# A change to a kernel

A Trainium2 kernel in Tile. Each change is traced through the code before it is run; then its result is given, and at the end why.

## The inputs

From the reference program:

~~~python
D_MODEL = 1024
BATCH = 1
SEQ = 1024
DEPTH = 1
HEAD_DIM = 64
ATTN_GROUPS = ((128, 1), (512, 4), (2048, 16))
N_GROUPS = len(ATTN_GROUPS)
ATTN_HEADS_PER_GROUP = 4
ATTN_GROUP_WIDTH = ATTN_HEADS_PER_GROUP * HEAD_DIM
Q_BLOCK = 128
ROPE_THETA = 10000.0
RWKV_HEADS = 8
RWKV_WIDTH = RWKV_HEADS * HEAD_DIM
DECAY_LORA = 32
ICLR_LORA = 32
GATE_LORA = 96
RWKV_GN_EPS = 64e-5
D_FF = 4 * D_MODEL
PLE_DIM = 256
NORM_EPS = 1e-6
ATTN_QKV_COLS = 3 * N_GROUPS * ATTN_GROUP_WIDTH
RWKV_SPLITS = (RWKV_WIDTH, 2 * RWKV_WIDTH, 3 * RWKV_WIDTH,
               3 * RWKV_WIDTH + DECAY_LORA, 3 * RWKV_WIDTH + DECAY_LORA + ICLR_LORA)
RWKV_COLS = 3 * RWKV_WIDTH + DECAY_LORA + ICLR_LORA + GATE_LORA
GATE_COLS = 2 * D_MODEL
IN_COLS = ATTN_QKV_COLS + RWKV_COLS + GATE_COLS
kernel_name = 'hybrid_dilated_attn_rwkv7_gated_block'
~~~

The reference program's inputs, by name, type and shape:

~~~text
x: float32 [1, 1024, 1024]
p: float32 [1, 1, 1024, 256]
mix_pre_norm: float32 [1, 1024]
w_in: float32 [1, 1024, 6048]
rwkv_mu: float32 [1, 1696]
rwkv_w0: float32 [1, 512]
rwkv_w2: float32 [1, 32, 512]
rwkv_a0: float32 [1, 512]
rwkv_a2: float32 [1, 32, 512]
rwkv_g2: float32 [1, 96, 512]
rwkv_k_k: float32 [1, 512]
rwkv_k_a: float32 [1, 512]
rwkv_r_k: float32 [1, 8, 64]
rwkv_ln_w: float32 [1, 512]
rwkv_ln_b: float32 [1, 512]
w_attn_up: float32 [1, 256, 1024]
w_rwkv_up: float32 [1, 512, 1024]
w_out: float32 [1, 1024, 1024]
mix_post_norm: float32 [1, 1024]
ffn_pre_norm: float32 [1, 1024]
w_ff_in: float32 [1, 1024, 4096]
w_ff_out: float32 [1, 4096, 1024]
ffn_post_norm: float32 [1, 1024]
w_ple: float32 [1, 256, 1024]
w_ple_gate: float32 [1, 1024, 1024]
ple_post_norm: float32 [1, 1024]
~~~

## The kernel

This version passes the check below. Parts that the changes do not touch are left out, as marked.

~~~python
import math
from contextlib import ExitStack
import numpy as np
import concourse.bass as bass
import concourse.tile as tile
from concourse import mybir
from concourse._compat import with_exitstack
F32 = mybir.dt.float32
F32R = mybir.dt.float32r
AF = mybir.ActivationFunctionType
OP = mybir.AluOpType
PSUM = bass.MemoryType.PSUM
DRAM = bass.MemoryType.DRAM
D = 1024
T = 1024
KT = D // 128
HD = 64
DILS = (1, 4, 16)
CH = 64
NCH = T // CH
RW = 512
NU = RW // 128
FF = 4096
EPS = 1e-6
GN_EPS = 64e-5
# ... lines 26 to 33 stand in the diff
@with_exitstack
def layer(ctx: ExitStack, tc: tile.TileContext, x, pT, wz, wup, w_out, wff1, w_ff2, w_ple, w_pleg,
          lora, prm, gains, cst, rope, out):
    nc = tc.nc
    V, S, G, PE, SY = nc.vector, nc.scalar, nc.gpsimd, nc.tensor, nc.sync
    const = ctx.enter_context(tc.tile_pool(name="const", bufs=1))
# ... lines 40 to 47 stand in the diff
    eps = cs[:, C_EPS:C_EPS + 1]
    omu = const.tile([128, 14], F32, name="omu")
    V.tensor_scalar(omu, pr[:, 0:14], -1.0, 1.0, op0=OP.mult, op1=OP.add)
    oka = const.tile([128, NU], F32, name="oka")
    V.tensor_scalar(oka, pr[:, P_KA:P_KA + NU], -1.0, 1.0, op0=OP.mult, op1=OP.add)
# ... lines 53 to 60 stand in the diff
        hi = wpool.tile([128, 1024], F32R, name="wh")
        S.activation(hi[:, :n], raw[:, :n], AF.Copy)
        lo = wpool.tile([128, 1024], F32R, name="wl")
        G.tensor_tensor(lo[:, :n], raw[:, :n], hi[:, :n], OP.subtract)
        return hi, lo
    def mm3(ps, pairs):
        n = len(pairs)
        for i, (ah, al, bh, bl) in enumerate(pairs):
            PE.matmul(ps, ah, bh, start=i == 0, stop=False)
            PE.matmul(ps, ah, bl, start=False, stop=False)
            PE.matmul(ps, al, bh, start=False, stop=i == n - 1)
    def rstd_of(ss, name):
        r = small.tile([128, 1], F32, name=name)
        S.activation(r, ss, AF.Sqrt, bias=eps, scale=1.0 / D)
# ... lines 75 to 84 left out
    psum = ctx.enter_context(tc.tile_pool(name="ps", bufs=1, space=PSUM))
    ust = ExitStack()
    upool = ust.enter_context(tc.tile_pool(name="u", bufs=1, side="right"))
    uT = [[upool.tile([128, KT, 512], F32R, name=f"u{p}{h}") for h in range(2)] for p in "hl"]
    with tc.tile_pool(name="xin", bufs=2) as xp:
        g0 = xp.tile([128, D], F32, name="g0", bufs=1)
        SY.dma_start(g0, gains[0:1, :].to_broadcast([128, D]))
        for i in range(8):
            xt = xp.tile([128, D], F32, name="xt", bufs=3)
            SY.dma_start(xt, x[i * 128:(i + 1) * 128, :])
            jk = xp.tile([128, D], F32, name="jk")
            ss = small.tile([128, 1], F32, name="ss")
            S.activation(jk, xt, AF.Square, accum_out=ss)
            r = rstd_of(ss, "rs")
            V.scalar_tensor_tensor(jk, xt, r, g0, op0=OP.mult, op1=OP.mult)
# ... lines 100 to 122 stand in the diff
        for h in range(2):
            ps = psum.tile([128, 512], F32, name="z", tag="z", bufs=3)
            mm3(ps[:m], [(hi[:, k * 128:k * 128 + m], lo[:, k * 128:k * 128 + m],
                          uT[0][h][:, k, :], uT[1][h][:, k, :]) for k in range(KT)])
            res.append(ps)
        return res
    def shifted(wi, dst, mu, om, m=128):
        ps = zmm(wi, m)
        for h in range(2):
            S.activation(dst[:m, h * 512:(h + 1) * 512], ps[h][:m], AF.Copy, scale=om[:m])
        V.scalar_tensor_tensor(dst[:m, 1:513], ps[0][:m], mu[:m], dst[:m, 1:513],
                               op0=OP.mult, op1=OP.add)
        V.scalar_tensor_tensor(dst[:m, 513:1024], ps[1][:m, 0:511], mu[:m], dst[:m, 513:1024],
                               op0=OP.mult, op1=OP.add)
    gate_n = [0]
    def gates(n):
        for _ in range(n):
            j = gate_n[0]
            if j == 16:
                return
# ... lines 143 to 157 stand in the diff
        for n, nm, pc in ((0, "r", P_MUR), (1, "k", P_MUK), (2, "v", P_MUV)):
            t = rtile([128, T], nm, nm)
            shifted(2 + 3 * w + n, t, pr[:, pc + w:pc + w + 1], omu[:, pc + w:pc + w + 1])
            t3.append(t)
# ... lines 162 to 201 stand in the diff
        S.activation(tmp, k, AF.Square, scale=pc(P_KK))
        S.activation(En, Ep, AF.Exp, scale=DECAY)
# ... lines 204 to 210 stand in the diff
        S.activation(rnf, rnf, AF.Sqrt)
# ... lines 212 to 222 stand in the diff
        V.tensor_tensor(AR[:, :, 64:128], c3(r), c3(Ep), OP.mult)
        G.tensor_tensor(kk, kk, a, OP.mult)
        V.tensor_tensor(BK[:, :, 0:64], c3(kk), c3(En), OP.mult)
# ... lines 226 to 247 stand in the diff
            for i in range(4):
# ... lines 249 to 314 stand in the diff
            zs = small.tile([64, 2, 64], F32, name="zs", bufs=2)
# ... lines 316 to 322 stand in the diff
                for h in range(2):
                    hp = slice(64 * h, 64 * h + 64)
                    PE.matmul(s3[hp, :], BT[:, c, hp], UV[:, c, hp], start=True, stop=True)
            if c % 8 == 0:
# ... lines 327 to 395 stand in the diff
        cosS = rope_sb[:, 0, :]
        sinS = rope_sb[:, 1, :]
        base = 14 + (g * 2 + hp) * 3
# ... lines 399 to 410 stand in the diff
            G.tensor_tensor(sw, sw, sinS, OP.mult)
            V.tensor_tensor(z, z, sw, OP.add)
            qk.append(z)
        q, k = qk
        vt = rtile([128, T], "v", "v")
        ps = zmm(base + 2)
# ... lines 417 to 431 stand in the diff
                sps = [psum.tile([128, 2, 256], F32, name="sc", tag=f"m{h}") for h in range(2)]
            first = b % (L // 128) == 0 if L >= 128 else True
            nk = 1 if first else 2
            msk = bdm if g == 2 else (band[:, 128:256] if first else band)
            n = nk * 128
# ... lines 437 to 440 left out
            for h in range(2):
                hs = slice(64 * h, 64 * h + 64)
# ... lines 443 to 446 left out
            nm = small.tile([128, 2], F32, name="nm")
# ... lines 448 to 451 left out
            tp = psum.tile([128, 4, 128], F32, name="pt", tag=f"s{1 + b % 2}")
# ... lines 453 to 462 left out
            if b % 4 == 0:
                po = psum.tile([128, 4, 128], F32, name="po", tag="s3")
            for h in range(2):
                hs = slice(64 * h, 64 * h + 64)
                for j in range(nk):
                    PE.matmul(po[:, b % 4, hs], P[:, 2 * h + j, :], vk[:, k0 // 128 + j, hs],
                              start=j == 0, stop=j == nk - 1)
# ... lines 470 to 476 stand in the diff
    def reorder(src, g, to_group):
# ... lines 478 to 490 stand in the diff
        rw2 = rtile([4, T], "row2", "a")
# ... lines 492 to 511 stand in the diff
        else:
            V.tensor_copy(den, t2)
        wgt.append(wg)
    V.reciprocal(den, den)
    for g in range(3):
        V.tensor_tensor(wgt[g], wgt[g], den, OP.mult)
        cg = reorder(wgt[g], g, 1)
        d = DILS[g]
        for hp in range(2):
# ... lines 521 to 525 left out
            for b in range(2):
# ... lines 527 to 532 left out
                else:
                    dst = OA[hp].rearrange("p (i r) -> p r i", r=d)[:, b * (d // 2):(b + 1) * (d // 2), :]
                    V.tensor_tensor(dst, dst, ps.rearrange("p (r i) -> p r i", i=L), OP.add)
    ust.close()
    mg = ctx.enter_context(tc.tile_pool(name="mg", bufs=1, side="right", reuse_waits="tile"))
    mT = [[mg.tile([128, KT, 512], F32R, name=f"mt{p}{h}", tag=f"mt{p}{h}") for h in range(2)]
          for p in "hl"]
    oaT = []
    for hp in range(2):
        hi = rtile([128, T], "oah", ("r", "Ep")[hp], F32R)
        lo = rtile([128, T], "oal", ("k", "En")[hp], F32R)
        S.activation(hi, OA[hp], AF.Copy)
        V.tensor_tensor(lo, OA[hp], hi, OP.subtract)
        oaT.append((hi, lo))
    orT = []
# ... lines 548 to 559 stand in the diff
    zi = [0]
    def bank(tags=("s1", "s2", "s3")):
        zi[0] += 1
        return psum.tile([128, 512], F32, name="bk", tag=tags[zi[0] % len(tags)])
    def zbank():
        return psum.tile([128, 512], F32, name="z", tag="z", bufs=3)
    for j in range(8):
        hi, lo = wload(wup[j], 768)
        ga = rtile([128, T], "ga", ("a", "tmp")[j % 2])
# ... lines 569 to 572 left out
        for h in range(2):
            hs = slice(h * 512, h * 512 + 512)
# ... lines 575 to 580 left out
            S.activation(mT[0][h][:, j, :], ga[:, hs], AF.Copy)
            V.tensor_tensor(mT[1][h][:, j, :], ga[:, hs], mT[0][h][:, j, :], OP.subtract)
    def load_half(src, kt, c, hi, lo):
        raw = wpool.tile([128, 1024], F32, name="wr")
        r3 = raw.rearrange("p (k c) -> p k c", k=2)
        SY.dma_start(r3, src[kt * 128:(kt + 2) * 128, c * 512:(c + 1) * 512].rearrange(
            "(k p) c -> p k c", p=128))
        S.activation(hi, r3, AF.Copy)
        G.tensor_tensor(lo, r3, hi, OP.subtract)
# ... lines 590 to 604 stand in the diff
        res = []
        for i in range(4):
            load_half(w_out, 2 * i, c, k2(pcs[i]), k2(pcs[4 + i]))
            for k in range(2):
                res.append((k2(pcs[i])[:, k, :], k2(pcs[4 + i])[:, k, :]))
        return res
    full = slice(0, 1024)
    half = (slice(0, 512), slice(512, 1024))
    wo0 = wo_half(0, GA)
    ss0 = const.tile([128, 8], F32, name="ss0")
    y0 = [rtile([128, 2, 512], "y0", t) for t in ("r", "k", "Ep", "En")]
    for i in range(8):
        if i == 1:
            wo1 = wo_half(1, GB)
        h, ts = i // 4, slice((i % 4) * 128, (i % 4) * 128 + 128)
# ... lines 620 to 626 stand in the diff
    SY.dma_start(gm, gains[1:2, :].to_broadcast([128, D]))
    SY.dma_start(gf, gains[2:3, :].to_broadcast([128, D]))
    pc0 = pieces(GA, "f0", F32R)
    fT = [[None, None], [None, None]]
# ... lines 631 to 655 left out
    def ss2(srcs, name, jks):
# ... lines 657 to 659 left out
        ss = small.tile([128, 1], F32, name="ss")
        V.tensor_tensor(ss, sc[:, 0:1], sc[:, 1:2], OP.add)
        return rstd_of(ss, name)
    for i in range(8):
        h, ts = i // 4, slice((i % 4) * 128, (i % 4) * 128 + 128)
        if i == 4:
            for p in range(2):
                fT[p][1] = mg.tile([128, KT, 512], F32R, name=f"f1{p}", tag=f"mt{'hl'[p]}0")
        xt = rtile([128, D], "xt", ("tmp", "Y")[i % 2])
# ... lines 669 to 676 stand in the diff
        r = rstd_of(ss, "rs")
        for c, y in ((1, ps), (0, y0[i // 2][:, i % 2])):
            V.scalar_tensor_tensor(hh[c], y, r, gm[:, half[c]], op0=OP.mult, op1=OP.mult)
            V.tensor_tensor(hh[c], hh[c], xt[:, half[c]], OP.add)
            SY.dma_start(h_scr[i][:, half[c]], hh[c])
        r = ss2(hh, "rs", [xt[:, half[0]], xt[:, half[1]]])
        for c in range(2):
# ... lines 684 to 690 stand in the diff
    w2 = pieces(GB, "w2", F32R)
    w2h, w2l = w2[0:4], w2[4:8]
    NG = FF // 512
    def wsplit(src, outs):
        raw = wpool.tile([128, 1024], F32, name="wr")
        SY.dma_start(raw, src)
        for hi, lo, sl in outs:
# ... lines 698 to 704 stand in the diff
            for h in range(2):
                ps = zbank()
# ... lines 707 to 713 stand in the diff
                V.tensor_tensor(h1[1][:, j, h, :], f2, h1[0][:, j, h, :], OP.subtract)
        for k in range(4):
            wsplit(w_ff2[(4 * g + k) * 128:(4 * g + k + 1) * 128, :], [(w2h[k], w2l[k], full)])
        for i in range(8):
            h, ts = i // 4, slice((i % 4) * 128, (i % 4) * 128 + 128)
            for c in range(2):
                ps = bank()
                mm3(ps, [(h1[0][:, k, h, ts], h1[1][:, k, h, ts], w2h[k][:, half[c]], w2l[k][:, half[c]])
# ... lines 722 to 726 left out
    pg = pieces(GA, "wpg", F32R)
# ... lines 728 to 734 left out
    sgr = mg.tile([128, 4, D], F32, name="sgr", tag="mth1")
    jkr = mg.tile([128, 4, D], F32, name="jkr", tag="mtl1")
    g4 = jkr[:, 0]
    SY.dma_start(g4, gains[4:5, :].to_broadcast([128, D]))
    for k in range(2):
        wsplit(pT[k * 128:(k + 1) * 128, :], [(pTs[0][k], pTs[1][k], full)])
        wsplit(w_ple[k * 128:(k + 1) * 128, :], [(wpe[0][k], wpe[1][k], full)])
    h2T = {}
    def finish(i):
# ... lines 744 to 750 stand in the diff
        hi = wpool.tile([128, KT, 128], F32R, name="wh")
        lo = wpool.tile([128, KT, 128], F32R, name="wl")
        put_T(a, hi, lo, 0)
        h2T[i] = (hi, lo)
    def gate_mm(i):
        hi, lo = h2T[i]
        for c in range(2):
            ps = zbank()
            mm3(ps, [(hi[:, k, :], lo[:, k, :], wpg[0][c][:, k, slice(None)], wpg[1][c][:, k, slice(None)])
# ... lines 760 to 774 left out
        V.scalar_tensor_tensor(sg, sg, r, g4, op0=OP.mult, op1=OP.mult)
# ... lines 776 to 788 left out
def _constants():
# ... lines 790 to 806 left out
    rope = np.empty((3, 2, 128, T), np.float32)
    for g, d in enumerate(DILS):
        order = np.arange(T).reshape(T // d, d).T.reshape(-1)
        rope[g, 0] = np.tile(cos[:, order], (4, 1))
        rope[g, 1] = np.tile(np.concatenate([-sin[:, order], sin[:, order]]), (2, 1))
    return c, rope
def _tiles(w, cols):
    k, n = w.shape[0] // 128, w.shape[1] // 128
    return np.ascontiguousarray(w.reshape(k, 128, n, 128).transpose(2, 1, 0, 3).reshape(n, 128, k * 128))
def _layout(inp):
    g = {k: np.asarray(v) for k, v in inp.items()}
# ... lines 818 to 825 stand in the diff
    for gi in range(3):
        for hp in range(2):
            for n in range(3):
                o = n * 768 + gi * 256 + hp * 128
                parts.append(wa[:, o:o + 128])
    for j in range(8):
        parts.append(wg[:, j * 128:j * 128 + 128])
# ... lines 833 to 843 stand in the diff
        "x": g["x"][0],
        "pT": np.ascontiguousarray(g["p"][0, 0].T),
        "wz": _tiles(np.concatenate(parts, 1), 48),
        "wup": _tiles(np.concatenate([g["w_attn_up"][0], g["w_rwkv_up"][0]], 0), 8),
        "w_out": g["w_out"][0],
        "wff1": _tiles(g["w_ff_in"][0], 32),
# ... lines 850 to 856 stand in the diff
        "cst": cst,
        "rope": rope,
    }
def kernel(**inputs):
# ... lines 861 to 866 left out
    for name in _INS:
        a = np.ascontiguousarray(lay[name])
        arrays[f"in_{name}_dram"] = a
        args.append(nc.dram_tensor(f"in_{name}_dram", a.shape, mybir.dt.from_np(a.dtype),
                                   kind="ExternalInput").ap())
    args.append(nc.dram_tensor("out_0_dram", (T, D), F32, kind="ExternalOutput").ap())
# ... lines 873 to 876 left out
~~~

## The check

Each version is built for the chip and then run in the instruction-level simulator with its race detector on. The run must end, and the outputs must be finite and agree with the reference within bounds. A version can fail by a data race, a semaphore race, a deadlock, NaN or inf, wrong values, a read of memory that it has not written, or a refusal by the build. The simulator fills memory that was never written with NaN and refuses most reads of bytes that still belong to an earlier tile. Tile gives a tile its slot at its first write; tiles of one tag take their slots in the order in which the code first writes them, while other ready work may be reordered; a deadlock over slots is found when the kernel is built.

## Change 1, to the kernel above

~~~diff
--- before.py
+++ after.py
@@ -26,8 +26,8 @@
 DECAY = math.exp(-0.5)
 SCALE = HD ** -0.5
 NEG = -1e30
-C_ID, C_MASK, C_BAND, C_BD, C_BLK, C_RST, C_EPS, C_GN = 0, 128, 256, 512, 640, 642, 706, 707
-N_CST = 708
+C_ID, C_MASK, C_BLK, C_RST, C_EPS, C_GN, C_BAND, C_BD = 0, 128, 256, 258, 322, 323, 324, 580
+N_CS0, N_CST = 324, 708
 P_MUR, P_MUK, P_MUV, P_MUX, P_W0, P_A0, P_KK, P_KA, P_RK, P_LW, P_LB = (
     0, 4, 8, 12, 14, 18, 22, 26, 30, 34, 38)
 N_PRM = 42
@@ -40,8 +40,8 @@
     small = ctx.enter_context(tc.tile_pool(name="small", bufs=4))
     wpool = ctx.enter_context(tc.tile_pool(name="w", bufs=2))
     dram = ctx.enter_context(tc.tile_pool(name="dram", bufs=1, space=DRAM))
-    cs = const.tile([128, N_CST], F32, name="cs")
-    SY.dma_start(cs, cst)
+    cs = const.tile([128, N_CS0], F32, name="cs")
+    SY.dma_start(cs, cst[:, 0:N_CS0])
     pr = const.tile([128, N_PRM], F32, name="pr")
     SY.dma_start(pr, prm)
     ident = cs[:, C_ID:C_ID + 128]
@@ -53,8 +53,8 @@
     o_scr = [dram.tile([128, T], F32, name=f"oscr{w}") for w in range(NU)]
     g_scr = [dram.tile([128, T], F32, name=f"gscr{j}") for j in range(16)]
     h_scr = [dram.tile([128, D], F32, name=f"hscr{i}") for i in range(8)]
-    m_scr = [dram.tile([64, CH // 2, CH // 2], F32, name=f"mscr{w}") for w in range(NU)]
-    t_scr = [dram.tile([3, 32, CH // 2, CH // 2], F32, name=f"tscr{w}") for w in range(NU)]
+    sa_scr = [dram.tile([128, T], F32, name=f"sascr{w}") for w in range(2 * NU)]
+    og_scr = [dram.tile([128, T], F32, name=f"ogscr{w}") for w in range(NU)]
     def wload(src, n=1024):
         raw = wpool.tile([128, 1024], F32, name="wr")
         SY.dma_start(raw[:, :n], src)
@@ -100,23 +100,19 @@
             to_T(jk, psum, f"m{i % 2}", uT[0][i // 4], uT[1][i // 4], i % 4)
     rt = ctx.enter_context(tc.tile_pool(name="rt", bufs=1, reuse_waits="tile"))
     pre = {}
-    for nm, shp in (("BT", [128, NCH, 128]), ("AM0", [128, 2, 4, 128]), ("AM1", [128, 2, 4, 128]),
-                    ("AM2", [128, 2, 4, 128]), ("AM3", [128, 2, 4, 128]), ("xwa", [128, T]),
-                    ("xg", [128, T]), ("AR", [128, NCH, 128]), ("BK", [128, NCH, 128]),
-                    ("UV", [128, NCH, 128]), ("v", [128, T]), ("r", [128, T]), ("k", [128, T]),
-                    ("Ep", [128, T]), ("En", [128, T]), ("a", [128, T]), ("kk", [128, T]),
-                    ("tmp", [128, T]), ("Y", [128, T])):
-        pre[nm] = rt.tile(shp, F32, name=nm, tag=nm, bufs=2 if nm == "v" else 1)
+    for nm, n in (("BT", 2048), ("TA0", 2048), ("TA1", 2048), ("AM", 2048), ("AR0", 2048),
+                  ("AR1", 2048), ("BK", 2048), ("UV", 2048), ("v", 1024), ("r", 1024), ("k", 1024),
+                  ("Ep", 1024), ("En", 1024), ("a", 1024), ("kk", 1024), ("tmp", 1024), ("Y", 1024),
+                  ("gst", 512), ("ex", 512), ("px", 512), ("pg", 512)):
+        pre[nm] = n
+    TAGN = dict(pre)
+    BUFS = {"v": 2, "gst": 2}
     def rtile(shape, name, tag, dt=F32):
-        t = pre.pop(tag, None)
-        if t is not None and list(t.shape) == list(shape):
-            return t
-        return rt.tile(shape, dt, name=name, tag=tag, bufs=2 if tag == "v" else 1)
-    w2a2 = rt.tile([64, RW], F32, name="w2a2")
-    SY.dma_start(w2a2[0:32], lora[0:32])
-    SY.dma_start(w2a2[32:64], lora[32:64])
-    g2 = rt.tile([96, RW], F32, name="g2")
-    SY.dma_start(g2, lora[64:160])
+        n = 1
+        for d in shape[1:]:
+            n *= d
+        assert n <= TAGN[tag], (shape, tag)
+        return rt.tile(shape, dt, name=name, tag=tag, bufs=BUFS.get(tag, 1))
     def zmm(wi, m=128):
         hi, lo = wload(wz[wi])
         res = []
@@ -143,15 +139,57 @@
             gate_n[0] += 1
             ps = zmm(32 + j)
             for h in range(2):
-                st = rt.tile([128, 512], F32, name="gst", bufs=2)
+                st = rtile([128, 512], "gst", "gst")
                 S.activation(st, ps[h], AF.Copy)
                 SY.dma_start(g_scr[j][:, h * 512:(h + 1) * 512], st)
-    xwa = rtile([128, T], "xwa", "xwa")
-    shifted(0, xwa, pr[:, P_MUX:P_MUX + 1], omu[:, P_MUX:P_MUX + 1], 64)
-    S.activation(xwa[0:32], xwa[0:32], AF.Tanh)
-    xg = rtile([128, T], "xg", "xg")
-    shifted(1, xg, pr[:, P_MUX + 1:P_MUX + 2], omu[:, P_MUX + 1:P_MUX + 2], 96)
+    wst = rtile([128, RW], "wst", "ex")
+    SY.dma_start(wst, lora[0:128])
+    wsh = rtile([128, RW], "wsh", "px", F32R)
+    V.tensor_copy(wsh, wst)
+    V.tensor_tensor(wsh[64:96], wst[64:96], wsh[64:96], OP.subtract)
+    a2l = rtile([128, RW], "a2l", "pg", F32R)
+    V.tensor_tensor(a2l[96:128], wst[96:128], wsh[96:128], OP.subtract)
+    g2 = rtile([128, 3, RW], "g2", "BK")
+    g2r = rtile([128, 2, RW], "g2r", "UV", F32R)
+    SY.dma_start(g2[0:96, 0], lora[128:224])
+    V.tensor_copy(g2r[0:96, 0], g2[0:96, 0])
+    V.tensor_tensor(g2r[0:96, 1], g2[0:96, 0], g2r[0:96, 0], OP.subtract)
+    xw = rtile([128, T], "xw", "tmp")
+    shifted(0, xw, pr[:, P_MUX:P_MUX + 1], omu[:, P_MUX:P_MUX + 1])
+    S.activation(xw[0:96], xw[0:96], AF.Tanh)
+    xwh = rtile([128, T], "xwh", "Y", F32R)
+    S.activation(xwh, xw, AF.Copy)
+    V.tensor_tensor(xwh[32:64], xw[32:64], xwh[32:64], OP.subtract)
+    xg = rtile([128, T], "xg", "Ep")
+    shifted(1, xg, pr[:, P_MUX + 1:P_MUX + 2], omu[:, P_MUX + 1:P_MUX + 2])
     S.activation(xg[0:96], xg[0:96], AF.Sigmoid)
+    xgh = rtile([128, T], "xgh", "kk", F32R)
+    xgl = rtile([128, T], "xgl", "BT", F32R)
+    S.activation(xgh, xg, AF.Copy)
+    V.tensor_tensor(xgl[0:96], xg[0:96], xgh[0:96], OP.subtract)
+    V.tensor_tensor(xgh[96:128], xg[96:128], xgh[96:128], OP.subtract)
+    for w in range(NU):
+        sl = slice(w * 128, w * 128 + 128)
+        for n in range(3):
+            dst = (sa_scr[2 * w], sa_scr[2 * w + 1], og_scr[w])[n]
+            for h in range(2):
+                hs = slice(h * 512, h * 512 + 512)
+                ps = psum.tile([128, 512], F32, name="lo", tag=("m0", "m1", "s1")[n])
+                if n == 0:
+                    PE.matmul(ps, wsh[0:96, sl], xwh[0:96, hs], start=True, stop=True)
+                elif n == 1:
+                    PE.matmul(ps, wsh[96:128, sl], xwh[96:128, hs], start=True, stop=False)
+                    PE.matmul(ps, wsh[96:128, sl], xgh[96:128, hs], start=False, stop=False)
+                    PE.matmul(ps, a2l[96:128, sl], xwh[96:128, hs], start=False, stop=True)
+                else:
+                    mm3(ps, [(g2r[0:96, 0, sl], g2r[0:96, 1, sl], xgh[0:96, hs], xgl[0:96, hs])])
+                st = rtile([128, 512], "lst", ("AR1", "TA0", "TA1")[n])
+                if n < 2:
+                    bc = (P_W0, P_A0)[n] + w
+                    S.activation(st, ps, AF.Sigmoid, bias=pr[:, bc:bc + 1])
+                else:
+                    S.activation(st, ps, AF.Copy)
+                SY.dma_start(dst[:, hs], st)
     RKV = {}
     def rkv(w):
         t3 = []
@@ -162,40 +200,37 @@
         RKV[w] = t3
     blk = cs[:, C_BLK:C_BLK + 2]
     mask = cs[:, C_MASK:C_MASK + 128]
-    def head_sums(src, n, name):
-        ps = psum.tile([128, 512], F32, name="hs", tag="m0")
+    rst = cs[:, C_RST:C_RST + 64]
+    def head_sums(src, n, tag):
+        ps = psum.tile([128, 512], F32, name="hs", tag=tag)
         for i in range(n):
             PE.matmul(ps[:, 2 * i:2 * i + 2], src[:, i * 128:(i + 1) * 128], blk, start=True, stop=True)
         return ps
-    def bcast_T(cols, i0, n):
-        ex = rt.tile([128, 4, 2, 64], F32, name="ex", tag="ex", bufs=1)
+    def bcast_T(cols, i0, tag, xtag):
+        ex = rtile([128, 4, 2, 64], "ex", xtag)
         G.tensor_copy(ex.rearrange("p a b c -> p (a b) c"),
-                      cols[:, i0:i0 + n, :].rearrange("p a b -> p (a b)")[:, :, None]
-                      .to_broadcast([128, 2 * n, 64]))
-        ps = psum.tile([128, 512], F32, name="bc", tag="m1")
-        for i in range(n):
+                      cols[:, i0:i0 + 4, :].rearrange("p a b -> p (a b)")[:, :, None]
+                      .to_broadcast([128, 8, 64]))
+        ps = psum.tile([128, 512], F32, name="bc", tag=tag)
+        for i in range(4):
             PE.transpose(ps[:, i * 128:(i + 1) * 128],
                          ex[:, i].rearrange("p b c -> p (b c)"), ident)
         return ps
     SB3 = [const.tile([128, 128], F32, name=f"S{i}") for i in range(3)]
     for t in SB3:
         V.memset(t, 0.0)
-    def rwkv_unit(w):
+    c3 = lambda t: t.rearrange("p (c t) -> p c t", c=NCH)
+    U = {}
+    def elementwise(w):
         r, k, v = RKV[w]
-        sl = slice(w * 128, w * 128 + 128)
         pc = lambda c: pr[:, c + w:c + w + 1]
         En = rtile([128, T], "En", "En")
         Ep = rtile([128, T], "Ep", "Ep")
         a = rtile([128, T], "a", "a")
         kk = rtile([128, T], "kk", "kk")
         tmp = rtile([128, T], "tmp", "tmp")
-        for p0, dst, bc in ((0, En, P_W0), (32, a, P_A0)):
-            for h in range(2):
-                hs = slice(h * 512, h * 512 + 512)
-                ps = psum.tile([128, 512], F32, name="lo", tag=f"m{h}")
-                PE.matmul(ps, w2a2[p0:p0 + 32, sl], xwa[p0:p0 + 32, hs], start=True, stop=True)
-                S.activation(dst[:, hs], ps, AF.Sigmoid, bias=pc(bc))
-        rst = cs[:, C_RST:C_RST + 64]
+        SY.dma_start(En, sa_scr[2 * w])
+        SY.dma_start(a, sa_scr[2 * w + 1])
         for c in range(NCH):
             V.tensor_tensor_scan(Ep[:, c * 64:c * 64 + 64], rst, En[:, c * 64:c * 64 + 64], 0.0,
                                  op0=OP.mult, op1=OP.add)
@@ -204,7 +239,7 @@
         S.activation(Ep, Ep, AF.Exp, scale=-DECAY)
         wc = small.tile([128, NCH], F32, name="wc", bufs=2)
         V.tensor_copy(wc, Ep[:, 63::64])
-        ps = head_sums(tmp, 8, "n2")
+        ps = head_sums(tmp, 8, "m0")
         rn = small.tile([128, 8, 2], F32, name="rn", bufs=2)
         rnf = rn.rearrange("p a b -> p (a b)")
         V.tensor_scalar(rnf, ps[:, 0:16], 1e-24, None, op0=OP.max)
@@ -212,11 +247,10 @@
         V.reciprocal(rnf, rnf)
         for h in range(2):
             hs = slice(h * 512, h * 512 + 512)
-            ps = bcast_T(rn, 4 * h, 4)
+            ps = bcast_T(rn, 4 * h, f"m{h}", "ex")
             V.scalar_tensor_tensor(kk[:, hs], k[:, hs], pc(P_KK), ps, op0=OP.mult, op1=OP.mult)
-        AR = rtile([128, NCH, 128], "AR", "AR")
+        AR = rtile([128, NCH, 128], "AR", f"AR{w % 2}")
         BK = rtile([128, NCH, 128], "BK", "BK")
-        c3 = lambda t: t.rearrange("p (c t) -> p c t", c=NCH)
         V.scalar_tensor_tensor(AR[:, :, 1:64], c3(kk)[:, :, 1:64], -1.0, c3(Ep)[:, :, 0:63],
                                op0=OP.mult, op1=OP.mult)
         V.tensor_scalar(AR[:, :, 0], kk[:, 0::64], -1.0, None, op0=OP.mult)
@@ -226,22 +260,57 @@
         V.tensor_scalar(a, a, pc(P_KA), oka[:, w:w + 1], op0=OP.mult, op1=OP.add)
         G.tensor_tensor(k, k, a, OP.mult)
         V.tensor_tensor(BK[:, :, 64:128], c3(k), c3(En), OP.mult)
-        AM = []
-        for q in range(4):
-            am = rtile([128, 2, 4, 128], "AM", f"AM{q}")
-            AM.append(am)
+        TA = rtile([128, 2, NCH, 64], "TA", f"TA{w % 2}")
+        for g in range(2):
             for h in range(2):
                 hp = slice(64 * h, 64 * h + 64)
-                ps = psum.tile([128, 4, 128], F32, name="A", tag=f"m{h}")
-                for c in range(4):
-                    PE.matmul(ps[:, c, :], BK[hp, 4 * q + c, :], AR[hp, 4 * q + c, :],
+                ps = psum.tile([128, 8, 64], F32, name="A", tag=f"m{h}")
+                for c in range(8):
+                    PE.matmul(ps[:, c, :], BK[hp, 8 * g + c, :], AR[hp, 8 * g + c, 0:64],
                               start=True, stop=True)
-                V.tensor_tensor(am[:, h], ps, mask[:, None, :].to_broadcast([128, 4, 128]), OP.mult)
-            for b in range(2):
-                b0 = 32 * b
-                SY.dma_start(m_scr[w][32 * b + 8 * q:32 * b + 8 * q + 8].rearrange("q s t -> s q t"),
-                             am[b0:b0 + 32, :, :, b0:b0 + 32].rearrange("s h c t -> s (h c) t"))
+                V.tensor_tensor(TA[:, h, 8 * g:8 * g + 8, :], ps,
+                                mask[:, None, 0:64].to_broadcast([128, 8, 64]), OP.mult)
         V.scalar_tensor_tensor(tmp, r, pc(P_RK), k, op0=OP.mult, op1=OP.mult)
+        ps = head_sums(tmp, 8, "m0")
+        bn = small.tile([128, 8, 2], F32, name="bn", bufs=2)
+        V.tensor_copy(bn.rearrange("p a b -> p (a b)"), ps[:, 0:16])
+        U[w] = dict(AR=AR, BK=BK, TA=TA, wc=wc, bn=bn, v=v)
+    def invert(w):
+        TA = U[w]["TA"].rearrange("p h c t -> p (h c) t")
+        Mp = rtile([64, 32, 32], "Mp", "a")
+        X = rtile([64, 32, 32], "X", "kk")
+        pt = rtile([64, 1024], "pt", "tmp")
+        G.memset(X, 0.0)
+        G.memset(X.rearrange("q t p -> q (t p)")[:, 0::33], 1.0)
+        for b in range(2):
+            q = slice(32 * b, 32 * b + 32)
+            V.transpose(Mp[q], TA[q, :, q].rearrange("s q t -> s t q"))
+        for s in range(31):
+            n = 31 - s
+            pv = pt[:, 0:(s + 1) * n].rearrange("q (t p) -> q t p", t=n)
+            V.tensor_tensor(pv, X[:, s:s + 1, 0:s + 1].to_broadcast([64, n, s + 1]),
+                            Mp[:, s + 1:, s:s + 1].to_broadcast([64, n, s + 1]), OP.mult)
+            V.tensor_tensor(X[:, s + 1:, 0:s + 1], X[:, s + 1:, 0:s + 1], pv, OP.add)
+        TQ = rtile([64, 32, 32], "TQ", "Ep")
+        V.transpose(TQ[0:32].rearrange("s q p -> s p q"), X[0:32].rearrange("q t p -> q p t"))
+        for b in range(2):
+            q = slice(32 * b, 32 * b + 32)
+            V.transpose(TA[q, :, q].rearrange("p q t -> p t q"), X[q])
+        for b in range(2):
+            ps = psum.tile([128, 16, 32], F32, name="tq", tag=f"m{b}")
+            for i in range(16):
+                p = 16 * b + i
+                PE.matmul(ps[32:64, i, :], TA[0:32, p, 32:64], TQ[0:32, p, :], start=True, stop=True)
+            V.tensor_copy(TQ[32:64, 16 * b:16 * b + 16, :], ps[32:64])
+        for b in range(2):
+            ps = psum.tile([128, 16, 32], F32, name="tr", tag=f"m{b}")
+            for i in range(16):
+                p = 16 * b + i
+                PE.matmul(ps[0:32, i, :], TQ[32:64, p, :], TA[32:64, p, 32:64], start=True, stop=True)
+            V.tensor_copy(TA[0:32, 16 * b:16 * b + 16, 32:64], ps[0:32])
+    def before_scan(w):
+        d = U[w]
+        v, AR, BK = d["v"], d["AR"], d["BK"]
         UV = rtile([128, NCH, 128], "UV", "UV")
         for b in range(2):
             ps = psum.tile([128, 4, 128], F32, name="vt", tag=f"m{b}")
@@ -249,66 +318,38 @@
                 PE.transpose(ps[:, i, :], v[:, (4 * b + i) * 128:(4 * b + i + 1) * 128], ident)
             S.activation(UV[64:128, 8 * b:8 * b + 8:2, :], ps[0:64], AF.Copy)
             S.activation(UV[64:128, 8 * b + 1:8 * b + 8:2, :], ps[64:128], AF.Copy)
+        AM = rtile([128, 2, NCH, 64], "AM", "AM")
         BT = rtile([128, NCH, 128], "BT", "BT")
-        for b in range(4):
-            ps = psum.tile([128, 4, 128], F32, name="bt", tag=f"m{b % 2}")
-            for i in range(4):
-                PE.transpose(ps[:, i, :], BK[:, 4 * b + i, :], ident)
-            S.activation(BT[:, 4 * b:4 * b + 4, :], ps, AF.Copy)
-        ps = head_sums(tmp, 8, "bn")
-        bn = small.tile([128, 8, 2], F32, name="bn", bufs=2)
-        V.tensor_copy(bn.rearrange("p a b -> p (a b)"), ps[:, 0:16])
+        for g in range(2):
+            for h in range(2):
+                hp = slice(64 * h, 64 * h + 64)
+                ps = psum.tile([128, 8, 64], F32, name="A", tag=f"m{h}")
+                for c in range(8):
+                    PE.matmul(ps[:, c, :], BK[hp, 8 * g + c, :], AR[hp, 8 * g + c, 64:128],
+                              start=True, stop=True)
+                V.tensor_tensor(AM[:, h, 8 * g:8 * g + 8, :], ps,
+                                mask[:, None, 64:128].to_broadcast([128, 8, 64]), OP.mult)
+            for b in range(2 * g, 2 * g + 2):
+                ps = psum.tile([128, 4, 128], F32, name="bt", tag=f"m{b % 2}")
+                for i in range(4):
+                    PE.transpose(ps[:, i, :], BK[:, 4 * b + i, :], ident)
+                S.activation(BT[:, 4 * b:4 * b + 4, :], ps, AF.Copy)
         for h in range(2):
             hs = slice(h * 512, h * 512 + 512)
-            ps = bcast_T(bn, 4 * h, 4)
+            ps = bcast_T(d["bn"], 4 * h, f"m{h}", "ex")
             V.tensor_tensor(v[:, hs], v[:, hs], ps, OP.mult)
-        Mp = rtile([64, 32, 32], "Mp", "a")
-        SY.dma_start(Mp, m_scr[w])
-        X = rtile([64, 32, 32], "X", "kk")
-        V.memset(X, 0.0)
-        V.memset(X.rearrange("q s t -> q (s t)")[:, 0::33], 1.0)
-        pt = rtile([64, 1024], "pt", "tmp")
-        for s in range(31):
-            n = 31 - s
-            pv = pt[:, 0:(s + 1) * n].rearrange("q (s t) -> q s t", t=n)
-            V.tensor_tensor(pv, X[:, 0:s + 1, s:s + 1].to_broadcast([64, s + 1, n]),
-                            Mp[:, s:s + 1, s + 1:].to_broadcast([64, s + 1, n]), OP.mult)
-            V.tensor_tensor(X[:, 0:s + 1, s + 1:], X[:, 0:s + 1, s + 1:], pv, OP.add)
-        V.tensor_copy(pt[0:32].rearrange("q (s t) -> q s t", t=32),
-                      X[0:32].rearrange("q s t -> q t s"))
-        SY.dma_start(t_scr[w][0:2].rearrange("b q s t -> (b q) s t"), X)
-        SY.dma_start(t_scr[w][2], pt[0:32].rearrange("q (s t) -> q s t", t=32))
-        TQ = rtile([64, 32, 32], "TQ", "Ep")
-        SY.dma_start(TQ[0:32], t_scr[w][2].rearrange("q s t -> s q t"))
-        for b in range(2):
-            b0 = 32 * b
-            for q in range(4):
-                SY.dma_start(AM[q][b0:b0 + 32, :, :, b0:b0 + 32].rearrange("s h c t -> s (h c) t"),
-                             t_scr[w][b, 8 * q:8 * q + 8].rearrange("q s t -> s q t"))
-        for b in range(2):
-            ps = psum.tile([128, 16, 32], F32, name="tq", tag=f"m{b}")
-            for i in range(16):
-                p = 16 * b + i
-                PE.matmul(ps[32:64, i, :], AM[p // 8][0:32, (p % 8) // 4, p % 4, 32:64],
-                          TQ[0:32, p, :], start=True, stop=True)
-            V.tensor_copy(TQ[32:64, 16 * b:16 * b + 16, :], ps[32:64])
-        for b in range(2):
-            ps = psum.tile([128, 16, 32], F32, name="tr", tag=f"m{b}")
-            for i in range(16):
-                p = 16 * b + i
-                PE.matmul(ps[0:32, i, :], TQ[32:64, p, :],
-                          AM[p // 8][32:64, (p % 8) // 4, p % 4, 32:64], start=True, stop=True)
-            for q in range(2):
-                V.tensor_copy(AM[2 * b + q][0:32, :, :, 32:64].rearrange("s h c t -> s (h c) t"),
-                              ps[0:32, 8 * q:8 * q + 8, :])
+        d.update(UV=UV, AM=AM, BT=BT)
+    def scan(w):
+        d = U[w]
+        AR, TA, AM, BT, UV, wc = d["AR"], d["TA"], d["AM"], d["BT"], d["UV"], d["wc"]
         Y = rtile([128, T], "Y", "Y")
+        d["Y"] = Y
         St = None
         yps = None
         for c in range(NCH):
-            am = AM[c // 4][:, :, c % 4]
             z = psum.tile([64, 2, 64], F32, name="zz", tag="s1")
             for h in range(2):
-                PE.matmul(z[:, h, :], am[64:128, h, 0:64], UV[64:128, c, 64 * h:64 * h + 64],
+                PE.matmul(z[:, h, :], TA[64:128, h, c, :], UV[64:128, c, 64 * h:64 * h + 64],
                           start=h == 0, stop=c == 0 and h == 1)
             if c:
                 PE.matmul(z.rearrange("p h v -> p (h v)"), AR[:, c, 0:64], St, start=False, stop=True)
@@ -316,7 +357,7 @@
             V.tensor_copy(zs, z)
             u = psum.tile([64, 2, 64], F32, name="uu", tag="s2")
             for h in range(2):
-                PE.matmul(u[:, h, :], am[0:64, h, 0:64], zs[:, h, :], start=True, stop=True)
+                PE.matmul(u[:, h, :], TA[0:64, h, c, :], zs[:, h, :], start=True, stop=True)
             V.tensor_copy(UV[0:64, c, :], u.rearrange("p h v -> p (h v)"))
             if c < NCH - 1:
                 s3 = psum.tile([128, 64], F32, name="s3", tag="s1")
@@ -327,69 +368,86 @@
                 yps = psum.tile([128, 8, 64], F32, name="yy", tag="s3")
             for h in range(2):
                 hp = slice(64 * h, 64 * h + 64)
-                PE.matmul(yps[hp, c % 8, :], UV[:, c, hp], am[:, h, 64:128], start=True, stop=c == 0)
+                PE.matmul(yps[hp, c % 8, :], UV[:, c, hp], AM[:, h, c, :], start=True, stop=c == 0)
             if c:
                 PE.matmul(yps[:, c % 8, :], St, AR[:, c, 64:128], start=False, stop=True)
             if c < NCH - 1:
                 Sn = SB3[(w * NCH + c) % 3]
+                if c:
+                    sw = small.tile([128, 128], F32, name="sw", bufs=1)
+                    S.activation(sw, St, AF.Copy, scale=wc[:, c:c + 1])
                 for h in range(2):
                     hp = slice(64 * h, 64 * h + 64)
                     wcc = wc[hp, c:c + 1]
                     if c:
-                        if h == 0:
-                            sw = small.tile([128, 64], F32, name="sw", bufs=2)
-                        G.tensor_scalar(sw[hp], St[hp, hp], wcc, None, op0=OP.mult)
-                        V.scalar_tensor_tensor(Sn[hp, hp], s3[hp], wcc, sw[hp], op0=OP.mult, op1=OP.add)
+                        V.scalar_tensor_tensor(Sn[hp, hp], s3[hp], wcc, sw[hp, hp],
+                                               op0=OP.mult, op1=OP.add)
                     else:
                         V.tensor_scalar(Sn[hp, hp], s3[hp], wcc, None, op0=OP.mult)
                 St = Sn
             if c % 8 == 7:
                 S.activation(Y[:, (c // 8) * 512:(c // 8) * 512 + 512],
                              yps.rearrange("p c t -> p (c t)"), AF.Copy)
-        post(w, Y, v, sl)
-    def post(w, Y, bv, sl):
+    def post(w):
+        Y, bv = U[w]["Y"], U[w]["v"]
         pc = lambda c: pr[:, c + w:c + w + 1]
         for h in range(2):
             hs = slice(h * 512, h * 512 + 512)
             y = Y[:, hs]
-            ps = head_sums(y, 4, "mean")
-            mc = small.tile([128, 4, 2], F32, name="mc")
+            gg = rtile([128, 512], "gg", "pg")
+            SY.dma_start(gg, og_scr[w][:, hs])
+            ps = head_sums(y, 4, "s1")
+            mc = small.tile([128, 4, 2], F32, name="mc", bufs=2)
             V.tensor_scalar(mc.rearrange("p a b -> p (a b)"), ps[:, 0:8], 1.0 / HD, None, op0=OP.mult)
-            ps = bcast_T(mc, 0, 4)
+            ps = bcast_T(mc, 0, "s2", "px")
             V.tensor_tensor(y, y, ps, OP.subtract)
-            sq = rt.tile([128, 512], F32, name="sq")
+            sq = rtile([128, 512], "sq", "px")
             S.activation(sq, y, AF.Square)
-            ps = head_sums(sq, 4, "var")
-            vc = small.tile([128, 4, 2], F32, name="vc")
+            ps = head_sums(sq, 4, "s1")
+            vc = small.tile([128, 4, 2], F32, name="vc", bufs=2)
             vf = vc.rearrange("p a b -> p (a b)")
             S.activation(vf, ps[:, 0:8], AF.Sqrt, bias=cs[:, C_GN:C_GN + 1], scale=1.0 / HD)
             V.reciprocal(vf, vf)
-            ps = bcast_T(vc, 0, 4)
+            ps = bcast_T(vc, 0, "s2", "px")
             V.scalar_tensor_tensor(y, y, pc(P_LW), ps, op0=OP.mult, op1=OP.mult)
             V.scalar_tensor_tensor(y, y, pc(P_LB), bv[:, hs], op0=OP.add, op1=OP.add)
-            ps = psum.tile([128, 512], F32, name="gg", tag="m1")
-            PE.matmul(ps, g2[:, sl], xg[0:96, hs], start=True, stop=True)
-            V.tensor_tensor(y, y, ps, OP.mult)
+            G.tensor_tensor(y, y, gg, OP.mult)
         SY.dma_start(o_scr[w], Y)
     rkv(0)
+    elementwise(0)
+    invert(0)
+    rkv(1)
+    gates(2)
     for w in range(NU):
-        rwkv_unit(w)
+        before_scan(w)
         if w + 1 < NU:
-            rkv(w + 1)
-        gates((4, 3, 3, 6)[w])
-    band = cs[:, C_BAND:C_BAND + 256]
-    bdm = cs[:, C_BD:C_BD + 128]
-    OA = [rt.tile([128, T], F32, name=f"OA{hp}", tag=("xwa", "xg")[hp]) for hp in range(2)]
-    O_tags = ("AM0", "AM1", "AM2", "AM3")
-    OB = rtile([128, 2, 8, 128], "OB", "BT")
+            elementwise(w + 1)
+            invert(w + 1)
+        with tc.high_priority():
+            scan(w)
+        if w + 2 < NU:
+            rkv(w + 2)
+        gates((2, 2, 4, 4)[w])
+        post(w)
+    amask = rtile([128, N_CST - N_CS0], "amask", "ex")
+    SY.dma_start(amask, cst[:, N_CS0:])
+    st_ = rtile([128, 512], "ast", "px")
+    sti = [0]
+    def stat():
+        i = sti[0]
+        sti[0] += 1
+        return st_[:, 32 * i:32 * i + 32].rearrange("p (a b) -> p a b", b=4)
+    band = amask[:, C_BAND - N_CS0:C_BAND - N_CS0 + 256]
+    bdm = amask[:, C_BD - N_CS0:C_BD - N_CS0 + 128]
+    oa2 = rtile([128, 2, T], "OA", "AM")
+    OA = [oa2[:, 0], oa2[:, 1]]
+    OGT = [rtile([128, 2, 8, 128], "OG", t) for t in ("BT", "TA0", "TA1")]
     SB = rtile([128, 4, 2, 256], "SB", "BK")
     PB = rtile([128, 4, 4, 128], "PB", "UV")
     ring = [0, 0]
     OG = {}
-    mcol, dcol = {}, {}
-    for g in range(3):
-        mcol[g] = const.tile([128, 8, 4], F32, name=f"mcol{g}")
-        dcol[g] = const.tile([128, 8, 4], F32, name=f"dcol{g}")
+    mcol = [stat() for g in range(3)]
+    dcol = [stat() for g in range(3)]
     def attn_unit(g, hp, par):
         d = DILS[g]
         L = T // d
@@ -399,12 +457,12 @@
         qk = []
         for n in range(2):
             tag = (("r", "Ep"), ("k", "En"))[n][par]
-            z = rt.tile([128, T], F32, name="qk", tag=tag)
+            z = rtile([128, T], "qk", tag)
             ps = zmm(base + n)
             for h in range(2):
                 S.activation(z.rearrange("p (r i) -> p i r", r=d)[:, h * (L // 2):(h + 1) * (L // 2), :],
                              ps[h].rearrange("p (i r) -> p i r", r=d), AF.Copy)
-            sw = rt.tile([128, T], F32, name="sw", tag=("a", "kk")[n])
+            sw = rtile([128, T], "sw", ("a", "kk")[n])
             for b in range(4):
                 SY.dma_start(sw[32 * b:32 * b + 32], z[32 * (b ^ 1):32 * (b ^ 1) + 32])
             V.tensor_tensor(z, z, cosS, OP.mult)
@@ -417,15 +475,13 @@
         for h in range(2):
             S.activation(vt.rearrange("p (r i) -> p i r", r=d)[:, h * (L // 2):(h + 1) * (L // 2), :],
                          ps[h].rearrange("p (i r) -> p i r", r=d), AF.Copy)
-        vk = rt.tile([128, 8, 128], F32, name="vk", tag=("tmp", "Y")[par])
+        vk = rtile([128, 8, 128], "vk", ("tmp", "Y")[par])
         for b in range(2):
             ps = psum.tile([128, 4, 128], F32, name="av", tag=f"m{b}")
             for i in range(4):
                 PE.transpose(ps[:, i, :], vt[:, (4 * b + i) * 128:(4 * b + i + 1) * 128], ident)
             S.activation(vk[:, 4 * b:4 * b + 4, :], ps, AF.Copy)
-        gi = g * 2 + hp
-        o = (OB[:, gi] if gi < 2 else
-             rt.tile([128, 8, 128], F32, name="og", tag=O_tags[gi - 2]))
+        o = OGT[g][:, hp]
         OG[g, hp] = o
         for b in range(8):
             if b % 2 == 0:
@@ -470,7 +526,7 @@
             if b % 4 == 3:
                 S.activation(o[:, b - 3:b + 1, :], po, AF.Copy)
     for g in range(3):
-        rope_sb = rtile([128, 2, T], "rope", "AR")
+        rope_sb = rtile([128, 2, T], "rope", f"AR{g % 2}")
         SY.dma_start(rope_sb, rope[g].rearrange("a p t -> p a t"))
         for hp in range(2):
             attn_unit(g, hp, hp)
@@ -478,13 +534,13 @@
         if g == 0:
             return src
         d = DILS[g]
-        row = rt.tile([4, T], F32, name="row", tag=("tmp", "Y")[to_group])
+        row = rtile([4, T], "row", ("tmp", "Y")[to_group])
         for b in range(2):
             ps = psum.tile([4, 512], F32, name="rw", tag=f"m{b}")
             for i in range(4):
                 PE.transpose(ps[:, i * 128:(i + 1) * 128], src[:, 4 * b + i, :], ident)
             V.tensor_copy(row[:, b * 512:(b + 1) * 512], ps)
-        dst = small.tile([128, 8, 4], F32, name="ro", bufs=8)
+        dst = mcol[g] if to_group else stat()
         ps = psum.tile([128, 32], F32, name="rc", tag="m0")
         rg = row.rearrange("p (r i) -> p i r", r=d) if not to_group else row.rearrange(
             "p (i r) -> p r i", r=d)
@@ -492,20 +548,21 @@
         V.tensor_copy(rw2.rearrange("p (x y) -> p x y", y=rg.shape[2]), rg)
         for i in range(8):
             PE.transpose(ps[:, 4 * i:4 * i + 4], rw2[:, i * 128:(i + 1) * 128], ident[0:4, 0:4])
-        V.tensor_copy(dst.rearrange("p a b -> p (a b)"), ps)
+        V.tensor_copy(dst, ps.rearrange("p (a b) -> p a b", b=4))
         return dst
     mt = [reorder(mcol[g], g, 0) for g in range(3)]
     dt = [reorder(dcol[g], g, 0) for g in range(3)]
-    M = small.tile([128, 8, 4], F32, name="M", bufs=1)
+    M = stat()
     V.tensor_tensor(M, mt[0], mt[1], OP.max)
     V.tensor_tensor(M, M, mt[2], OP.max)
-    den = small.tile([128, 8, 4], F32, name="den", bufs=1)
+    den = stat()
     wgt = []
+    T2 = stat()
     for g in range(3):
-        wg = small.tile([128, 8, 4], F32, name=f"wg{g}", bufs=1)
+        wg = stat()
         V.tensor_tensor(wg, mt[g], M, OP.subtract)
         S.activation(wg, wg, AF.Exp, scale=SCALE)
-        t2 = small.tile([128, 8, 4], F32, name="t2", bufs=2)
+        t2 = T2
         V.tensor_tensor(t2, wg, dt[g], OP.mult)
         if g:
             V.tensor_tensor(den, den, t2, OP.add)
@@ -548,12 +605,8 @@
     for w in range(NU):
         raw = wpool.tile([128, 1024], F32, name="wr")
         SY.dma_start(raw, o_scr[w])
-        if w == 1:
-            hi = rtile([128, T], "orh", "v", F32R)
-            lo = rtile([128, T], "orl", "v", F32R)
-        else:
-            hl = rtile([128, 2, T], "orw", {0: "AR", 2: "BK", 3: "UV"}[w], F32R)
-            hi, lo = hl[:, 0], hl[:, 1]
+        hl = rtile([128, 2, T], "orw", ("AR0", "AR1", "BK", "UV")[w], F32R)
+        hi, lo = hl[:, 0], hl[:, 1]
         S.activation(hi, raw, AF.Copy)
         G.tensor_tensor(lo, raw, hi, OP.subtract)
         orT.append((hi, lo))
@@ -590,15 +643,15 @@
     def pieces(tags, name, dt):
         out_ = []
         for tag in tags:
-            if tag in ("BT", "AR", "BK", "UV"):
+            if TAGN[tag] == 2048:
                 t = rtile([128, 2, 1024], name, tag, dt)
                 out_ += [t[:, 0], t[:, 1]]
             else:
                 out_.append(rtile([128, 1024], name, tag, dt))
         return out_
-    GA = ("BT", "AM0", "AM1", "AM2", "AM3", "xwa", "xg")
-    GB = ("AR", "BK", "UV", "v", "v")
-    GC = ("r", "k", "Ep", "En", "a", "kk", "tmp", "Y")
+    GA = ("BT", "TA0", "TA1", "AM")
+    GB = ("AR0", "AR1", "BK", "UV")
+    GC = ("r", "k", "Ep", "En", "a", "kk", "v", "v")
     k2 = lambda t: t.rearrange("p (k c) -> p k c", k=2)
     def wo_half(c, tags):
         pcs = pieces(tags, f"wo{c}", F32R)
@@ -620,7 +673,7 @@
         ps = zbank()
         mm3(ps, [(mT[0][h][:, k, ts], mT[1][h][:, k, ts], wo0[k][0], wo0[k][1]) for k in range(KT)])
         V.tensor_copy(y0[i // 2][:, i % 2], ps)
-        jk = rt.tile([128, 512], F32, name="jk", tag="gst", bufs=2)
+        jk = rtile([128, 512], "jk", "gst")
         S.activation(jk, y0[i // 2][:, i % 2], AF.Square, accum_out=ss0[:, i:i + 1])
     gm = rtile([128, D], "gm", "a")
     gf = rtile([128, D], "gf", "kk")
@@ -669,8 +722,8 @@
         SY.dma_start(xt, x[i * 128:(i + 1) * 128, :])
         ps = zbank()
         mm3(ps, [(mT[0][h][:, k, ts], mT[1][h][:, k, ts], wo1[k][0], wo1[k][1]) for k in range(KT)])
-        hh = [rt.tile([128, 512], F32, name="hh", tag=(("w2a2", "g2"), ("ex", "sq"))[i % 2][c])
-              for c in range(2)]
+        ht = rtile([128, 2, 512], "hh", "v")
+        hh = [ht[:, 0], ht[:, 1]]
         ss = small.tile([128, 1], F32, name="ss")
         S.activation(hh[1], ps, AF.Square, accum_out=ss)
         V.tensor_tensor(ss, ss, ss0[:, i:i + 1], OP.add)
@@ -684,7 +737,8 @@
             V.scalar_tensor_tensor(hh[c], hh[c], r, gf[:, half[c]], op0=OP.mult, op1=OP.mult)
         put_T(hh, fT[0][h], fT[1][h], i % 4)
     acc = pieces(GC, "acc", F32)
-    g3 = [rt.tile([128, 512], F32, name="g3", tag=t) for t in ("w2a2", "g2")]
+    g3t = rtile([128, 2, 512], "g3", "tmp")
+    g3 = [g3t[:, 0], g3t[:, 1]]
     for c in range(2):
         SY.dma_start(g3[c], gains[3:4, half[c]].to_broadcast([128, 512]))
     h1 = [mg.tile([128, 4, 2, 512], F32R, name=f"h1{p}", tag=f"mt{'hl'[p]}1") for p in range(2)]
@@ -698,7 +752,7 @@
             S.activation(hi, raw[:, sl], AF.Copy)
             G.tensor_tensor(lo, raw[:, sl], hi, OP.subtract)
     def tmp2(name):
-        return rt.tile([128, 512], F32, name=name, tag="gst", bufs=2)
+        return rtile([128, 512], name, "gst")
     for g in range(NG):
         for j in range(4):
             hi, lo = wload(wff1[4 * g + j])
@@ -707,7 +761,7 @@
                 mm3(ps, [(hi[:, k * 128:(k + 1) * 128], lo[:, k * 128:(k + 1) * 128],
                           fT[0][h][:, k, slice(None)], fT[1][h][:, k, slice(None)]) for k in range(KT)])
                 f1 = tmp2("f1")
-                f2 = rt.tile([128, 512], F32, name="f2", tag=("ex", "sq")[h])
+                f2 = rtile([128, 512], "f2", ("ex", "px")[h])
                 S.activation(f1, ps, AF.Relu)
                 V.tensor_tensor(f2, f1, f1, OP.mult)
                 S.activation(h1[0][:, j, h, :], f2, AF.Copy)
@@ -744,7 +798,7 @@
         a = [acc[i][:, half[0]], acc[i][:, half[1]]]
         r = ss2(a, "rs", [tmp2("j0"), tmp2("j1")])
         for c in range(2):
-            hl = rt.tile([128, 512], F32, name="hl", tag=("ex", "sq")[c])
+            hl = rtile([128, 512], "hl", ("ex", "px")[c])
             SY.dma_start(hl, h_scr[i][:, half[c]])
             V.scalar_tensor_tensor(a[c], a[c], r, g3[c], op0=OP.mult, op1=OP.mult)
             V.tensor_tensor(a[c], a[c], hl, OP.add)
@@ -818,8 +872,8 @@
     w = g["w_in"][0]
     A, R = 3 * 768, 1696
     wa, wr, wg = w[:, :A], w[:, A:A + R], w[:, A + R:]
-    z = np.zeros((D, 64), w.dtype)
-    parts = [wr[:, 1536:1600], z, wr[:, 1600:1696], z[:, :32]]
+    xw, xa = wr[:, 1536:1568], wr[:, 1568:1600]
+    parts = [xw, xw, xw, xa, wr[:, 1600:1696], xa]
     for u in range(NU):
         for n in range(3):
             parts.append(wr[:, n * RW + u * 128:n * RW + u * 128 + 128])
@@ -833,11 +887,11 @@
         parts.append(wg[:, D + j * 128:D + j * 128 + 128])
     cst, rope = _constants()
     mu = g["rwkv_mu"][0]
-    pad = np.zeros(64, mu.dtype)
+    mw, ma = mu[1536:1568], mu[1568:1600]
     c4 = lambda v: v.reshape(NU, 128).T
     prm = [c4(mu[0:512]), c4(mu[512:1024]), c4(mu[1024:1536]),
-           np.concatenate([mu[1536:1600], pad])[:, None],
-           np.concatenate([mu[1600:1696], pad[:32]])[:, None]]
+           np.concatenate([mw, mw, mw, ma])[:, None],
+           np.concatenate([mu[1600:1696], ma])[:, None]]
     for n in ("rwkv_w0", "rwkv_a0", "rwkv_k_k", "rwkv_k_a", "rwkv_r_k", "rwkv_ln_w", "rwkv_ln_b"):
         prm.append(c4(g[n][0].reshape(RW)))
     return {
@@ -850,7 +904,7 @@
         "w_ff2": g["w_ff_out"][0],
         "w_ple": g["w_ple"][0],
         "w_pleg": g["w_ple_gate"][0],
-        "lora": np.concatenate([g["rwkv_w2"][0], g["rwkv_a2"][0], g["rwkv_g2"][0]], 0),
+        "lora": np.concatenate([g["rwkv_w2"][0]] * 3 + [g["rwkv_a2"][0], g["rwkv_g2"][0]], 0),
         "prm": np.ascontiguousarray(np.concatenate(prm, 1)),
         "gains": np.concatenate([g[n] for n in ("mix_pre_norm", "mix_post_norm", "ffn_pre_norm",
                                                 "ffn_post_norm", "ple_post_norm")], 0),
~~~

### Trace

1. The diff, in order.
   - Constants are repacked: `cs` holds 324 columns, and band and bd move to a later `amask`.
   - `m_scr`/`t_scr` go; `sa_scr` and `og_scr` come.
   - `pre` becomes a word table, and `rtile` asserts against it. Tags become TA0, TA1, AM, AR0, AR1, ex, px, pg.
   - LoRA products run up front, in split F32R, on m0, m1 and s1.
   - `rwkv_unit` splits into `elementwise`, `invert`, `before_scan`, `scan` and `post`, with a new loop and new `gates` counts.
   - The triangular inverse uses `V.transpose` instead of DRAM round trips.
   - Attention statistics go to slices of one `ast` tile; OA, OG and rope change tags.
   - orw, GA, GB, GC, hh, g3, jk, f2 and hl change tags.
   - The host repeats w columns, mu and lora rows.

2. Constants. ID 0–128, MASK 128–256, BLK 256–258, RST 258–322, EPS 322, GN 323, BAND 324–580, BD 580–708. `amask` is 384 wide, starts at 324, and is sliced at 0–256 and 256–384. These agree with `N_CST = 708`.

3. LoRA operands. The host rows are w2 three times (0–96), a2 (96–128) and g2 (128–224), matching `lora[0:128]` and `lora[128:224]`. `wsh` rows are hi, hi, lo and a2-hi; `xwh` rows are hi, lo, hi and xa-hi. The K=96 product is therefore hi·hi + hi·lo + lo·hi. For a2, `xgh[96:128]` holds the low part of xa, since part 1 ends in `xa` and the Sigmoid touches only `xg[0:96]`. The three matmuls at rows 96–128 share one row tile and accumulate in m1. All rows read have writers.

4. Inverse layout. `V.transpose(Mp[q], TA[q, :, q].rearrange("s q t -> s t q"))`: block t turns [s, unit] into [unit, s], so Mp[unit, t, s] = M[s, t].
   - s=0: n=31, X[t≥1, 0] += X[0,0]·M[0,t]. s=15: n=16, a 16 by 16 update. s=30: n=1, row 31, columns 0–30.
   - pt needs at most 16·16 = 256 words of 1024.
   - Writing back, block t turns [unit, p] into [p, unit], so TA[p, unit, t] = X[t, p]. `TQ[0:32]` receives [t, unit, p], the same arrangement the removed DMAs produced.
   - Unit order is (h c) in both TA and the two matmul loops. Each transpose stays in its quadrant, and both dimensions are 32.

5. Do slots deadlock on "v" (2 buffers)? `rkv(2)` is written before `post(0)` in the code, and its v needs the slot that `post(0)` still reads. `post(0)` needs Y, og_scr, px, pg, s1 and s2, none held by `rkv(2)`. The blocked v keeps two of the three z banks, which stalls only gates. Other ready work may pass, so the chain ends at `post(0)`. r and k are free by then, because `elementwise(1)` precedes `rkv(2)`. BK(w) is last read in `before_scan(w)`, before BK(w+1) is written; AR and TA alternate.

6. Scan. `sw` scales all of St, whose off-diagonal blocks are zero from the memset of SB3; the diagonal slices are then added. `TA[64:128]` is untouched by the inverse, as z requires. AM takes AR columns 64–128 with mask columns 64–128, and TA takes 0–64.

7. rt: 8·2048 + 2·1024 + 8·1024 + 2·512 + 3·512 = 29184 words = 116736 B. u is 65536 B and w is 24576 B: 206848 B together, against about 208 KiB usable. Visible const: cs 1296, pr 168, omu 56, oka 16, SB3 1536, ss0 32 = 3104 B. Visible small: zs 1024, sw 512, wc, rn and bn 128 each, mc and vc 64 each, and ss, rs and nm, which at 32 B per slot take 384: about 2.4 KB. That leaves some 0.4 KB before tiles in unprinted lines, so the total cannot be closed, and no overflow follows from the printed lines.

8. Statistics. `stat()` is called for mcol 3, dcol 3, reorder to_group=0 4, M 1, den 1, T2 1 and wg 3: 16 slices of 32 columns = 512. The last ends exactly at the tile's end. `mcol[g]` is overwritten only after its reordered copy exists.

9. Late tags. GA and GB give eight pieces each; GC gives eight with v twice. hh on v finishes before acc on v; xt on tmp ends before g3t. These agree.

10. Gates: are all 16 scratch tiles filled? Each pass of `gates` takes `j = gate_n[0]`, adds one, and writes `g_scr[j]`. The removed call `gates((4, 3, 3, 6)[w])` summed to 16. Now there is `gates(2)` before the loop (j = 0, 1), then `gates((2, 2, 4, 4)[w])`: w=0 gives j = 2, 3; w=1 gives 4, 5; w=2 gives 6–9; w=3 gives 10–13. The total is 14. The guard `if j == 16: return` is never reached.

11. Does another line write `g_scr[14]` or `g_scr[15]`? The loop tail goes straight to `post(w)` and `amask`; the `attn_unit` calls and the reorder section show no further call. The only printed write is in `gates`. Unprinted lines inside `attn_unit` are unknown, but a call there would have been a no-op when the loop already made 16.

12. Are those tiles read? The declaration is `g_scr = [... for j in range(16)]`, and the merge `for j in range(8)` loads `ga` in lines left out. The host appends, for each j, an attention gate block and then a `D + j * 128` block, so output j needs tiles 2j and 2j+1. For j=7 those are tiles 14 and 15, never written. Nothing else could supply those gates.

13. Weighing. The inverse and LoRA algebra close, and the v ordering resolves. The missing two gates do not depend on schedule: the merge should read DRAM tiles that no instruction wrote, holding NaN. The forecast is a read of never-written memory, with NaN spreading downstream as the second way it could show.

Verdict before the run: it reads memory that it has not written, or goes out of bounds (chance of passing: 7 in 100).

### Result

The version produced NaN or inf.

~~~text
NonfiniteError: gscr14_92 has 131072 nan elements, 100%
~~~

## Trying a fix

Steps 10 to 12 found it. The message's `gscr14_92` is `g_scr[14]`, and 131072 is 128 by 1024, the whole tile. `gates(2)` plus 12 calls in the loop stop at index 13. The loop tuple must supply two more, for tiles 14 and 15.

~~~diff
--- before.py
+++ after.py
@@ -428,5 +428,5 @@
         if w + 2 < NU:
             rkv(w + 2)
-        gates((2, 2, 4, 4)[w])
+        gates((2, 2, 4, 6)[w])
         post(w)
     amask = rtile([128, N_CST - N_CS0], "amask", "ex")
~~~

With the last entry at 6, the counts are 2 + 2 + 2 + 4 + 6 = 16, so every `g_scr` tile is written in full before the merge. The added passes reuse z, the w pool and gst, so they add no space. At w = 3 no `rkv` waits for a v slot. The remaining risk is a numerical fault in the inverse, the split LoRA or the late tags that the NaN hid. Chance of passing: 88 in 100.

The patched version passed the check.

The run confirms the count: with 16 passes the version ends with finite outputs within bounds (it was not run on a chip). The patch cures the fault and adds only the two missing passes. It gives up nothing of the change but the size of the last batch; `gates(2)` before the loop was another place. The cause's "12 calls in the loop" should read 12 passes: `gates((2, 2, 4, 4)[w])` is called four times.

## Why change 1 failed

The check's description decides the case: memory that was never written holds NaN, and a count in the code shows which tiles no instruction wrote. Before the change, the tuple `(4, 3, 3, 6)` protected these lines, since its sum is the length of `g_scr`. A chip would be harmed too (not run): two gate blocks would be whatever DRAM held, since no instruction computes them.

The trace in hindsight. The forecast named the right cause; the failure came as NaN in `g_scr[14]` itself. Steps 10 and 12 decided it. One detail of step 1 is false: `jk` does not change its tag, which is "gst" with two buffers before and after; nothing later rests on it.

Step 12 rests on left-out merge lines for how the gates are read, and step 11 on unprinted lines of `attn_unit` holding no call. The message settles that doubt for the first of the two tiles. Step 7 could not close its total. The failing version got as far as running and the patched version adds no tile tag, so space did not stop either. The `v` deadlock that step 5 asked about and ruled out did not occur: the patched version keeps the same order of calls in the loop and passed. The trace named no second fault, and the run showed none.

To carry over. When calls that each advance a shared counter are redistributed over a new schedule, add up the new counts against the number of buffers later read; an early-return guard hides an excess but not a shortfall.
